# A change to a kernel

A Trainium2 kernel in raw Bass. Each change is traced through the code before it is run; then its result is given, and at the end why.

## The inputs

From the reference program:

~~~python
D_MODEL = 1024
BATCH = 1
SEQ = 256
DEPTH = 2
N_MIXERS = 2
WINDOWS = (128, 512, 2048)
DILATIONS = (1, 4, 16)
N_GROUPS = len(WINDOWS)
N_HEADS = 16
HEAD_DIM = D_MODEL // N_HEADS
ROPE_THETA = 10000.0
POOL_SIZES = (2, 4, 8, 16)
N_POOL_GROUPS = len(POOL_SIZES)
POOL_CH = D_MODEL // N_POOL_GROUPS
D_FF = ((8 * D_MODEL // 3 + 255) // 256) * 256
N_EXPERTS = 8
TOP_K = 2
D_FF_EXPERT = 7 * D_MODEL // 2
MOE_BLOCK = 256
RMS_EPS = 1e-6
MASK_VALUE = -1e30
kernel_name = 'hybrid_dilated_attn_pool_moe_trunk'
_drawn_inputs = setup_inputs
def setup_inputs(seed: int = 0) -> dict:
    key = jax.random.key(seed)
    ks = jax.random.split(key, 16)
    n_even = (DEPTH + 1) // 2
    n_odd = DEPTH // 2
    f32 = jnp.float32
    def nrm(k, shape, fan_in):
        return jax.random.normal(k, shape, f32) * (fan_in ** -0.5)
    def gain(k, shape):
        return 1.0 + 0.1 * jax.random.normal(k, shape, f32)
    return {
        'x': jax.random.normal(ks[0], (BATCH, SEQ, D_MODEL), f32),
        'mix_norm': gain(ks[1], (DEPTH, D_MODEL)),
        'ffn_norm': gain(ks[2], (DEPTH, D_MODEL)),
        'attn_w_qkv': nrm(ks[3], (n_even, D_MODEL, N_GROUPS * 3 * D_MODEL), D_MODEL),
        'attn_w_o': nrm(ks[4], (n_even, D_MODEL, D_MODEL), D_MODEL),
        'pool_w': nrm(ks[5], (n_odd, N_POOL_GROUPS, POOL_CH, POOL_CH), POOL_CH),
        'pool_scale': gain(ks[6], (n_odd, D_MODEL)),
        'dense_w_gate': nrm(ks[7], (n_even, D_MODEL, D_FF), D_MODEL),
        'dense_w_up': nrm(ks[8], (n_even, D_MODEL, D_FF), D_MODEL),
        'dense_w_down': nrm(ks[9], (n_even, D_FF, D_MODEL), D_FF),
        'moe_router': nrm(ks[10], (n_odd, D_MODEL, N_EXPERTS), D_MODEL),
        'moe_w_gate': nrm(ks[11], (n_odd, N_EXPERTS, D_MODEL, D_FF_EXPERT), D_MODEL),
        'moe_w_up': nrm(ks[12], (n_odd, N_EXPERTS, D_MODEL, D_FF_EXPERT), D_MODEL),
        'moe_w_down': nrm(ks[13], (n_odd, N_EXPERTS, D_FF_EXPERT, D_MODEL), D_FF_EXPERT),
        'final_norm': gain(ks[14], (D_MODEL,)),
    }
def setup_inputs(seed=0):
    import zlib
    import numpy as np
    out = dict(_drawn_inputs(seed))
    spreads = {}
    factors = {}
    for name, (base, spread) in spreads.items():
        noise = np.random.default_rng([zlib.crc32(name.encode()), seed]).standard_normal(out[name].shape)
        drawn = base * np.exp(spread * noise) if base else spread * noise
        out[name] = __import__('jax').numpy.asarray(drawn.astype(out[name].dtype))
    for name, factor in factors.items():
        out[name] = (out[name] * factor).astype(out[name].dtype)
    return out
~~~

## The kernel

This version passes the check below. Parts that the changes do not touch are left out, as marked.

~~~python
from contextlib import ExitStack
import concourse.bass as bass
from concourse import mybir
ALU = mybir.AluOpType
ACT = mybir.ActivationFunctionType
AX = mybir.AxisListType
F32 = mybir.dt.float32
F32R = mybir.dt.float32r
I32 = mybir.dt.int32
U32 = mybir.dt.uint32
P = 128
SEQ = 256
TT = SEQ // P
D = 1024
KD = D // P
GROUPS = 3
HEADS = 16
HD = 64
QW = 256
QUARTERS = D // QW
QH = QW // HD
D_FF = 2816
FB = 256
N_FB = D_FF // FB
E = 8
D_FFE = 3584
EB = 512
N_EB = D_FFE // EB
POOL_SIZES = (2, 4, 8, 16)
PG = len(POOL_SIZES)
EPS = 1e-6
MASKED = -1e30
SCALE = HD ** -0.5
UNIT = 2048
RAW = 4
RING = 11
SPLIT = 3
N_QKV = QUARTERS * GROUPS * 3
U_WO = N_QKV
U_DENSE = U_WO + QUARTERS
U_POOL = U_DENSE + 3 * N_FB
U_MOE = U_POOL + 1
UE = 6 * N_EB
N_STEP = HEADS * TT // 2
DENSE_SEQ = []
# ... lines 46 to 50 left out
MOE_SEQ = []
# ... lines 52 to 56 left out
EXPERT_SLOT = [_j % RING for _j in range(2 * RING)]
# ... lines 58 to 65 left out
def is_v(u):
    return u % 3 == 2
# ... lines 68 to 71 left out
PIECES = tuple((n, t) for n in range(2) for t in range(TT))
ORDER = []
# ... lines 74 to 92 left out
START = 1
CONSTS = 16 * 6
EMPTY = SEQ
SCATTER = ((0, 0, 7), (0, 1, 6), (1, 0, 3), (1, 1, 5))
def program(nc, x_in, ffn_norm, pool_scale, router, final_norm, units, expert_units, mask_in, cos_in, sin_in, ident_in, iota_in,
# ... lines 98 to 100 left out
    with ctx:
        def sb(name, shape, dt=F32, scope=ctx):
            return scope.enter_context(nc.sbuf_tensor(name, shape, dt))
        def sem(name):
            return ctx.enter_context(nc.semaphore(name))
# ... lines 106 to 115 left out
        rows = sb("rows", [P, 3, D])
# ... lines 117 to 119 left out
        before = sb("before", [P, TT, SEQ])
# ... lines 121 to 125 left out
        posm = sb("posm", [P, TT, E])
        gate_w = sb("gate_w", [P, TT, E])
# ... lines 128 to 166 left out
        sg = sb("sg", [P, EB])
# ... lines 168 to 170 left out
        pick = sb("pick", [P, TT, P], F32R)
        place = sb("place", [P, SEQ], F32R)
        picked = rows[:, 0, :]
        token_f32 = sb("token_f32", [P, TT, 2])
        token = sb("token", [P, TT, 2], F32R)
        row_of = sb("row_of", [P, 1], U32)
        hn_rows = nc.dram_tensor("hn_rows", (SEQ + 1, D), F32, kind="Internal").ap()
        def hidden_T(b):
            if b < N_EB - 1:
                return hT_hi, hT_lo
            return [half[:, EB:2 * EB].rearrange("p (k s) -> p k s", k=4) for half in (y_hi, y_lo)]
# ... lines 182 to 185 left out
        ps = [ctx.enter_context(nc.psum_tensor(f"bank{n}", [P, 512], F32)) for n in range(8)]
# ... lines 187 to 210 left out
        pooled, pool_scaled, pool_added = sem("pooled"), sem("pool_scaled"), sem("pool_added")
# ... lines 212 to 215 left out
        overs_summed, routed, tie_ready = sem("overs_summed"), sem("routed"), sem("tie_ready")
        pick_ready, gather_ready = sem("pick_ready"), sem("gather_ready")
        xg_hi_ready, xg_lo_ready = sem("xg_hi_ready"), sem("xg_lo_ready")
        silu_ready, h_ready, htr_ready = sem("silu_ready"), sem("h_ready"), sem("htr_ready")
        hT_hi_ready, hT_lo_ready = sem("hT_hi_ready"), sem("hT_lo_ready")
        place_tr, place_ready = sem("place_tr"), sem("place_ready")
        y_hi_ready, y_lo_ready = sem("y_hi_ready"), sem("y_lo_ready")
        token_ready, row_sum_ready, row_of_ready = sem("token_ready"), sem("row_sum_ready"), sem("row_of_ready")
        empty_stored, rows_stored, picked_landed, picked_tr = sem("empty_stored"), sem("rows_stored"), sem("picked_landed"), sem("picked_tr")
        ssq_ready, weighted_ready, out_ready = sem("ssq_ready"), sem("weighted_ready"), sem("out_ready")
        scatter_ready, x_added, out_stored = sem("scatter_ready"), sem("x_added"), sem("out_stored")
        MEMSETS = 2 * E + 2
        block = ctx.enter_context(nc.Block())
        def unit_source(u):
            return units[u].rearrange("p (k n) -> p k n", k=2)
        def expert_source(j, e):
            return expert_units[j, bass.ds(e, 1)].rearrange("a p (k n) -> (a p) k n", k=2)
# ... lines 233 to 236 left out
        def home(u, i=0):
            if u < U_MOE:
                return raw[:, u % RAW, :], raw_landed[u % RAW], 16 * (u // RAW + 1)
            e, j = divmod(u - U_MOE, UE)
            before, uses = ring_uses(j)
            slot = EXPERT_SLOT[j]
            return ring[slot], ring_landed[slot], 16 * (before + 1 + uses * e) + 16 * uses * i
        def split_hi(act, u, i=0):
            where, landed, value = home(u, i)
            act.wait_ge(landed, value)
            if u >= SPLIT:
                act.wait_ge(unit_used, u + 1 - SPLIT + UE * i)
            nc.scalar.activation(w_hi[:, u % SPLIT, :], where, ACT.Copy).then_inc(hi_ready, 1)
        def split_lo(dve, u, i=0):
            dve.wait_ge(hi_ready, u + 1 + UE * i)
            nc.vector.tensor_tensor(w_lo[:, u % SPLIT, :], home(u, i)[0],
                                    w_hi[:, u % SPLIT, :].bitcast(F32), ALU.subtract).then_inc(lo_ready, 1)
# ... lines 254 to 269 left out
                                        ALU.subtract).then_inc(ready, 1)
        def gathers_before(g):
            return 0 if isinstance(g, int) and g == 0 else g - E + 1
        def rstd(m, t):
            return stat[:, m, 6 + t:7 + t]
        def halves(u, at, n):
            return w_hi[:, u % SPLIT, at:at + n], w_lo[:, u % SPLIT, at:at + n]
# ... lines 277 to 284 left out
        def _(sp):
            def load(src, home):
                where, landed, _value = home
                sp.dma_start(where.rearrange("p (k n) -> p k n", k=src.shape[1]), src).then_inc(landed, 16)
            sp.dma_start(ident[:, :], ident_in).then_inc(ident_landed, 16)
            sp.dma_start(x[:, :, :], x_in.rearrange("(t p) d -> p t d", p=P)).then_inc(x_landed, 16)
            for u in range(U_MOE):
                if u == RAW:
                    sp.wait_ge(tie_ready, MEMSETS)
                    for n in range(2):
                        sp.dma_start(hn_rows[EMPTY:EMPTY + 1, n * EB:(n + 1) * EB], sg[0:1, :]).then_inc(empty_stored, 16)
                if u >= RAW:
                    sp.wait_ge(lo_ready, u - RAW + 1)
                load(unit_source(u), home(u))
# ... lines 299 to 303 left out
            for j in range(UE):
# ... lines 305 to 310 left out
                if j == RING - 1:
                    sp.wait_ge(hn_ready, TT)
                    sp.dma_start(hn_rows[0:SEQ, :].rearrange("(t p) d -> p t d", p=P), hn[:, :, :]).then_inc(rows_stored, 16)
                    sp.wait_ge(rows_stored, 16)
                load(expert_source(j, 0), home(U_MOE + j))
            def expert(i, e):
                for j in range(UE):
                    sp.wait_ge(lo_ready, U_MOE + slot_before(j) + 1 + i * UE)
                    load(expert_source(j, e), home(U_MOE + j, i))
            with sp.Fori(1, E) as e:
                expert(e, e)
            sp.wait_ge(routed, 1)
            more = sp.value_load(over_i[0:1, 0:1], min_val=0, max_val=1)
            def store_output():
                for t, ready in ((0, hn_ready), (1, out_ready)):
# ... lines 326 to 337 left out
        def _(pool):
# ... lines 339 to 358 left out
                pool.wait_ge(hnsplit_hi, t + 1)
                nc.gpsimd.tensor_tensor(a_lo[:, t * D:(t + 1) * D], hn[:, t, :], a_hi[:, t * D:(t + 1) * D].bitcast(F32),
                                        ALU.subtract).then_inc(hnsplit_lo, 1)
            pool.wait_ge(empty_stored, 32)
            pool.wait_ge(rows_stored, 16)
            for e in range(1, E):
                pool.wait_ge(row_of_ready, e)
                if e > 1:
                    pool.wait_ge(picked_tr, 2 * (e - 1))
                nc.gpsimd.indirect_dma_start(picked, None, hn_rows[:, :],
                                             bass.IndirectOffsetOnAxis(ap=row_of[:, 0:1], axis=0)).then_inc(picked_landed, 16)
        @block.scalar
        def _(act):
            act.dma_start(gain_col[:, :, :], gain_col_in.rearrange("p (m k) -> p m k", m=4)).then_inc(gains_landed, 16)
            def load_table(func, n=0):
# ... lines 374 to 376 left out
            def root(m):
                act.wait_ge(var_ready, m + 1)
                nc.scalar.activation(stat[:, m, 4:4 + TT], stat[:, m, 2:2 + TT], ACT.Sqrt).then_inc(std_ready, 1)
# ... lines 380 to 383 left out
            def split_all(m, turns):
                for k in range(KD):
                    if k % 2 == 0:
                        act.wait_ge(tr_ready, turns + k // 2 + 1)
                    split_turned(m, k)
# ... lines 389 to 505 left out
            def gather(g):
                for n in range(2):
                    act.wait_ge(gather_ready, 4 * gathers_before(g) + 2 * n + 1)
                    gathered_hi(n)
            def expert(i, last, by_rows):
                at = U_MOE + i * UE
                load_table(ACT.Silu, 1)
                for j, (kind, b, half) in enumerate(MOE_SEQ):
                    if kind == "up" and half == 0:
                        act.wait_ge(unit_used, at + j)
                        act.wait_ge(h_ready, START + i * N_EB + b)
                        nc.scalar.activation(sg[:, :], ps[2 + b % 2][:, :], ACT.Silu).then_inc(silu_ready, 1)
                    if half == 1 and (kind == "gate" and b or kind == "down" and b == N_EB - 2):
                        d = b - 1 if kind == "gate" else b + 1
                        act.wait_ge(htr_ready, START + i * N_EB + d + 1)
                        nc.scalar.activation(hidden_T(d)[0][:, :, :], ps[6][:, :].rearrange("p (k s) -> p k s", k=4), ACT.Copy)\
                            .then_inc(hT_hi_ready, 1)
                    if (kind, b, half) == ("up", 1, 1):
                        act.wait_ge(place_tr, i + 1)
                        nc.scalar.activation(place[:, :], ps[7][:, 0:SEQ], ACT.Copy).then_inc(place_ready, 1)
                    if by_rows and not last and j >= UE - 2:
                        n = j - (UE - 2)
                        act.wait_ge(picked_tr, 2 * i + n + 1)
                        gathered_hi(n)
                    if last and j + 2 == UE - 1:
                        split_last_hi(act, U_MOE + UE - 1, i)
                    elif j and (j + 2 < UE or not last):
                        split_hi(act, U_MOE + j + 2, i)
                for n in range(2):
                    if last and n == 0:
                        act.wait_ge(y_first_ready, (i + 1) // E)
                    else:
                        act.wait_ge(unit_used, at + UE)
                    nc.scalar.activation(y_hi[:, n * 512:(n + 1) * 512], ps[n][:, :], ACT.Copy)\
                        .then_inc(y_hi_ready, 1)
                if not last:
                    if not by_rows:
                        gather(i + 1)
                    split_hi(act, U_MOE + UE + 2, i)
            act.wait_ge(empty_stored, 32)
            def round_of_experts(first):
                gather(first)
                with act.Fori(0, E - 1) as e:
                    expert(e + first, False, first == 0)
                more = None
                if not first:
                    act.wait_ge(routed, 1)
                    more = act.value_load(over_i[0:1, 0:1], min_val=0, max_val=1)
                expert(first + E - 1, True, first == 0)
                load_table(ACT.Sqrt, 2 if first else 0)
                return more
            def finish(first):
                junk = (hn[:, 0, 0:512], sg[:, :], hn[:, 0, 512:D], h[:, :])
                for q, (n, t, _bank) in enumerate(SCATTER):
                    act.wait_ge(x_added, START + 4 * (first + E - 1) + q + 1)
                    nc.scalar.activation(junk[q], x[:, t, n * 512:(n + 1) * 512], ACT.Square, scale=D ** -0.5,
                                         accum_out=ssq[:, n, t:t + 1]).then_inc(ssq_ready, 1)
                root(4)
                act.wait_ge(rstd_ready, 5)
                for n in range(2):
                    cols = slice(n * 512, (n + 1) * 512)
                    act.wait_ge(weighted_ready, n + 1)
                    nc.scalar.activation(hn[:, 1, cols], hn[:, 1, cols], ACT.Copy, scale=rstd(4, 1)).then_inc(out_ready, 1)
# ... lines 569 to 578 left out
        def _(dve):
# ... lines 580 to 605 left out
            def split_all(m, before_these):
                split_turned(m, before_these, range(KD))
# ... lines 608 to 738 left out
                .then_inc(router_ready, 1)
            split_all(2, 2 * KD + QUARTERS)
            dve.wait_ge(consts_landed, CONSTS)
            nc.vector.tensor_copy(token[:, :, :], token_f32[:, :, :]).then_inc(token_ready, 1)
            for q, (n, t) in enumerate(PIECES):
                if n == 0:
                    dve.wait_ge(pooled, 1)
# ... lines 746 to 764 left out
            def chain(instruction):
                steps[0] += 1
                instruction.then_inc(route_step, 1)
                dve.wait_ge(route_step, steps[0])
# ... lines 769 to 795 left out
            def pick_slots(i, first):
                shift = 0 if first == 0 else P
                for t in range(TT):
                    nc.vector.tensor_scalar(pick[:, t, :], iota[:, shift:shift + P], posm[:, t, bass.ds(i - first, 1)],
                                            None, ALU.is_equal).then_inc(pick_ready, 1)
            def picked_lo(i, n):
                dve.wait_ge(xg_hi_ready, 2 * (i + 1) + n + 1)
                nc.vector.tensor_tensor(xg_lo[:, 4 * n:4 * n + 4, :],
                                        ps[(3, 5)[n]][:, :].rearrange("p (k s) -> p k s", k=4),
                                        xg_hi[:, 4 * n:4 * n + 4, :].bitcast(F32), ALU.subtract).then_inc(xg_lo_ready, 1)
            def gather(g):
                for n in range(2):
                    dve.wait_ge(gather_ready, 4 * gathers_before(g) + 2 * n + 2)
                    nc.vector.tensor_copy(xg_lo[:, 4 * n:4 * n + 4, :],
                                          ps[(2, 4)[n]][:, :].rearrange("p (k s) -> p k s", k=4)).then_inc(xg_lo_ready, 1)
            def add_scattered(i, first, q):
                n, t, bank = SCATTER[q]
                dve.wait_ge(scatter_ready, 4 * i + q + 1)
                cols = x[:, t, n * 512:(n + 1) * 512]
                nc.vector.scalar_tensor_tensor(cols, ps[bank][:, :], gate_w[:, t, bass.ds(i - first, 1)], cols,
                                               ALU.mult, ALU.add).then_inc(x_added, 1)
            def expert(i, first, last):
                at = U_MOE + i * UE
                by_rows = first == 0 and not last
                for j, (kind, b, half) in enumerate(MOE_SEQ):
                    if j and MOE_SEQ[j - 1][0] == "up" and MOE_SEQ[j - 1][2] == 1:
                        d = MOE_SEQ[j - 1][1] + i * N_EB
                        dve.wait_ge(unit_used, at + j)
                        dve.wait_ge(silu_ready, d + 1)
                        dve.wait_ge(htr_ready, START + d)
                        nc.vector.tensor_tensor(h[:, :], sg[:, :], ps[4 + MOE_SEQ[j - 1][1] % 2][:, :], ALU.mult)\
                            .then_inc(h_ready, 1)
                    if half == 1 and (kind == "gate" and b or kind == "down" and b == N_EB - 2):
                        d = b - 1 if kind == "gate" else b + 1
                        dve.wait_ge(hT_hi_ready, i * N_EB + d + 1)
                        h_hi, h_lo = hidden_T(d)
                        nc.vector.tensor_tensor(h_lo[:, :, :], ps[6][:, :].rearrange("p (k s) -> p k s", k=4),
                                                h_hi[:, :, :].bitcast(F32), ALU.subtract).then_inc(hT_lo_ready, 1)
                    if (kind, b, half) == ("gate", 3, 0) and not last:
                        dve.wait_ge(place_tr, i + 1)
                        pick_slots(i + 1, first)
                    if (kind, b, half) == ("up", 4, 0) and by_rows:
                        dve.wait_ge(row_sum_ready, i + 1)
                        nc.vector.tensor_scalar(row_of[:, :], ps[7][:, SEQ:SEQ + 1], float(EMPTY), None, ALU.add)\
                            .then_inc(row_of_ready, 1)
                    if by_rows and j >= UE - 2:
                        picked_lo(i, j - (UE - 2))
                    if last and j + 2 == UE - 1:
                        split_last_lo(dve, U_MOE + UE - 1, i, (i + 1) // E)
                    elif j >= 3 and (j + 2 < UE or not last):
                        split_lo(dve, U_MOE + j + 2, i)
                for n in range(2):
                    dve.wait_ge(y_hi_ready, 2 * i + n + 1)
                    cols = slice(n * 512, (n + 1) * 512)
                    nc.vector.tensor_tensor(y_lo[:, cols], ps[n][:, :], y_hi[:, cols].bitcast(F32), ALU.subtract)\
                        .then_inc(y_lo_ready, 1)
                if not last and not by_rows:
                    gather(i + 1)
                if not last:
                    split_lo(dve, U_MOE + UE + 2, i)
                for q in range(len(SCATTER)):
                    add_scattered(i, first, q)
                    if q % 2 and not last:
                        split_lo(dve, U_MOE + UE + 3 + q // 2, i)
            def round_of_experts(first):
                if first:
                    pick_slots(first, first)
                else:
                    split_lo(dve, U_MOE + 1)
                gather(first)
                if not first:
                    split_lo(dve, U_MOE + 2)
                if not first:
                    dve.wait_ge(overs_summed, 1)
                    nc.vector.tensor_scalar(over_i[:, :], ps[7][:, 0:1], 1.0, None, ALU.min).then_inc(routed, 1)
                for j in range(3, 5):
                    split_lo(dve, U_MOE + first * UE + j)
                with dve.Fori(0, E - 1) as e:
                    expert(e + first, first, False)
                more = None
                if not first:
                    dve.wait_ge(routed, 1)
                    more = dve.value_load(over_i[0:1, 0:1], min_val=0, max_val=1)
                expert(first + E - 1, first, True)
                return more
            def finish(first):
                dve.wait_ge(x_added, START + 4 * (first + E))
                for n in range(2):
                    cols = slice(n * 512, (n + 1) * 512)
                    nc.vector.tensor_tensor(hn[:, 1, cols], x[:, 1, cols], rows[:, 2, cols], ALU.mult).then_inc(weighted_ready, 1)
                dve.wait_ge(ssq_ready, 4)
                nc.vector.scalar_tensor_tensor(stat[:, 4, 2:2 + TT], ssq[:, 0, :], EPS, ssq[:, 1, :], ALU.add, ALU.add)\
                    .then_inc(var_ready, 1)
                invert(4)
                for n in range(2):
                    cols = slice(n * 512, (n + 1) * 512)
                    nc.vector.scalar_tensor_tensor(hn[:, 0, cols], x[:, 0, cols], rstd(4, 0), rows[:, 2, cols],
                                                   ALU.mult, ALU.mult).then_inc(hn_ready, 1)
            for counter in (h_ready, hT_lo_ready, x_added, y_lo_ready):
                dve.sem_inc(counter, START)
            pick_slots(0, 0)
            chain(nc.vector.tensor_scalar(far, posm[:, :, :], float(P), None, ALU.is_ge))
# ... lines 898 to 908 left out
        def _(pe):
# ... lines 910 to 1119 left out
            def gather(g):
                for n in range(2):
                    for src, bank in ((a_hi, ps[(3, 5)[n]]), (a_lo, ps[(2, 4)[n]])):
                        for q in range(4):
                            for t in range(TT):
                                c = t * D + (4 * n + q) * P
                                last = nc.tensor.matmul(bank[:, q * P:(q + 1) * P], src[:, c:c + P],
                                                        pick[:, t, :], start=t == 0, stop=t == TT - 1)
                        last.then_inc(gather_ready, 1)
            def turn_hidden(i, b):
                pe.wait_ge(h_ready, START + i * N_EB + b + 1)
                pe.wait_ge(hT_lo_ready, START + i * N_EB + b)
                if b == 0:
                    pe.wait_ge(x_added, START + 4 * i)
                for q in range(4):
                    last = nc.tensor.transpose(ps[6][:, q * P:(q + 1) * P], h[:, q * P:(q + 1) * P], ident[:, :])
                last.then_inc(htr_ready, 1)
            def turn_picked(i):
                pe.wait_ge(picked_landed, 16 * (i + 1))
                for n in range(2):
                    for q in range(4):
                        c = (4 * n + q) * P
                        last = nc.tensor.transpose(ps[(3, 5)[n]][:, q * P:(q + 1) * P], picked[:, c:c + P], ident[:, :])
                    last.then_inc(picked_tr, 1)
            def unit(i, j, last_one, by_rows):
                at = U_MOE + i * UE
                kind, b, half = MOE_SEQ[j]
                u = U_MOE + j
                if kind == "gate" and b == 0:
                    pe.wait_ge(xg_hi_ready, 2 * i + half + 1)
                    pe.wait_ge(xg_lo_ready, 2 * i + half + 1)
                if kind == "gate" and half == 0:
                    if b == 1:
                        pe.wait_ge(x_added, START + 4 * i)
                    elif b:
                        pe.wait_ge(h_ready, START + i * N_EB + b - 1)
                if kind == "down" and half == 0:
                    pe.wait_ge(hT_lo_ready, START + i * N_EB + b + 1)
                    if b == 0:
                        pe.wait_ge(y_lo_ready, START + 2 * i)
                in_parts = last_one and j == UE - 1
                if in_parts:
                    pe.wait_ge(first_lo_ready, (i + 1) // E)
                else:
                    pe.wait_ge(lo_ready, at + j + 1)
                if kind == "down":
                    h_hi, h_lo = hidden_T(b)
                    for k in range(2):
                        if in_parts and k:
                            pe.wait_ge(lo_ready, at + j + 1)
                        for n in range(2):
                            first = b == 0 and half == 0 and k == 0
                            final = b == N_EB - 1 and half == 1 and k == 1
                            last = product(ps[n][:, :], h_hi[:, 2 * half + k, :], h_lo[:, 2 * half + k, :],
                                           halves(u, k * D + n * 512, 512), first, final)
                            if in_parts and k and n == 0:
                                last.then_inc(y_first_ready, 1)
                else:
                    bank = ps[(2 if kind == "gate" else 4) + b % 2]
                    for k in range(4):
                        q = 4 * half + k
                        last = product(bank[:, :], xg_hi[:, q, :], xg_lo[:, q, :], halves(u, k * 512, 512),
                                       q == 0, q == KD - 1)
                last.then_inc(unit_used, 1)
                if kind == "gate" and half == 0 and b:
                    turn_hidden(i, b - 1)
                if (kind, b, half) == ("up", 1, 0):
                    pe.wait_ge(x_added, START + 4 * i)
                    for t in range(TT):
                        last = nc.tensor.transpose(ps[7][:, t * P:(t + 1) * P], pick[:, t, :].bitcast(F32), ident[:, :])
                    last.then_inc(place_tr, 1)
                if (kind, b, half) == ("gate", 4, 0) and by_rows:
                    pe.wait_ge(pick_ready, TT * (i + 2))
                    pe.wait_ge(token_ready, 1)
                    pe.wait_ge(place_ready, i + 1)
                    for t in range(TT):
                        last = nc.tensor.matmul(ps[7][:, SEQ:SEQ + 2], pick[:, t, :], token[:, t, :],
                                                start=t == 0, stop=t == TT - 1)
                    last.then_inc(row_sum_ready, 1)
                if (kind, b, half) == ("up", N_EB - 1, 1) and by_rows:
                    turn_picked(i)
                if (kind, b, half) == ("down", N_EB - 2, 0):
                    turn_hidden(i, N_EB - 1)
            def scatter(i, last_one):
                pe.wait_ge(place_ready, i + 1)
                for q, (n, t, bank) in enumerate(SCATTER):
                    if t == 0:
                        pe.wait_ge(y_lo_ready, START + 2 * i + n + 1)
                    if q == 2 and not last_one:
                        pe.wait_ge(xg_hi_ready, 2 * i + 4)
                        pe.wait_ge(xg_lo_ready, 2 * i + 4)
                    cols = slice(n * 512, (n + 1) * 512)
                    nc.tensor.matmul(ps[bank][:, :], place[:, t * P:(t + 1) * P], y_hi[:, cols], start=True, stop=False)
                    nc.tensor.matmul(ps[bank][:, :], place[:, t * P:(t + 1) * P], y_lo[:, cols], start=False, stop=True)\
                        .then_inc(scatter_ready, 1)
            def expert(i, first, last_one):
                by_rows = first == 0 and not last_one
                for j in range(1, UE):
                    unit(i, j, last_one, by_rows)
                if not last_one:
                    if not by_rows:
                        pe.wait_ge(pick_ready, TT * (i + 2))
                        gather(i + 1)
                    unit(i + 1, 0, False, False)
                scatter(i, last_one)
            def round_of_experts(first):
                pe.wait_ge(pick_ready, TT * (first + 1))
                if first:
                    pe.wait_ge(x_added, START + 4 * first)
                pe.wait_ge(hnsplit_hi, TT)
                pe.wait_ge(hnsplit_lo, TT)
                gather(first)
                if not first:
                    pe.wait_ge(over_ready, 1)
                    nc.tensor.matmul(ps[7][:, 0:1], ones[:, :], over[:, 0:1], start=True, stop=True)\
                        .then_inc(overs_summed, 1)
                unit(first, 0, False, False)
                with pe.Fori(0, E - 1) as e:
                    expert(e + first, first, False)
                expert(first + E - 1, first, True)
# ... lines 1240 to 1248 left out
def shape_constants():
# ... lines 1250 to 1257 left out
        rows = slice(t * P, (t + 1) * P)
# ... lines 1259 to 1271 left out
    ident = np.eye(P, dtype=np.float32)
    iota = np.tile(np.arange(SEQ, dtype=np.float32), (P, 1))
    before = np.triu(np.ones((SEQ, SEQ), np.float32), 1)
    token = np.repeat(np.arange(SEQ, dtype=np.float32)[:, None] - EMPTY, 2, axis=1)
    return order, dict(mask_in=mask, cos_in=cos, sin_in=sin, ident_in=ident, iota_in=iota,
                       before_in=before, poolmat_in=pool, inv_count_in=inv_count, token_in=np.ascontiguousarray(token))
INPUTS = ("x", "mix_norm", "ffn_norm", "attn_w_qkv", "attn_w_o", "pool_w", "pool_scale", "dense_w_gate",
# ... lines 1279 to 1299 left out
    for j, (kind, b, half) in enumerate(MOE_SEQ):
# ... lines 1301 to 1306 left out
def kernel(**inputs):
# ... lines 1308 to 1325 left out
    args = [nc.dram_tensor(f"in_{name}", a.shape, mb.dt.from_np(a.dtype), kind="ExternalInput").ap()
            for name, a in arrays.items()]
    args.append(nc.dram_tensor("out_0", (SEQ, D), F32, kind="ExternalOutput").ap())
# ... lines 1329 to 1334 left out
~~~

## The check

Each version is built for the chip and then run in the instruction-level simulator with its race detector on. The run must end, and the outputs must be finite and agree with the reference within bounds. A version can fail by a data race, a semaphore race, a deadlock, NaN or inf, wrong values, a read of memory that it has not written, or a refusal by the build. The simulator fills memory that was never written with NaN and refuses most reads of bytes that still belong to an earlier tile.

## Change 1, to the kernel above

~~~diff
--- before.py
+++ after.py
@@ -172,9 +172,13 @@
         place = sb("place", [P, SEQ], F32R)
         picked = rows[:, 0, :]
         token_f32 = sb("token_f32", [P, TT, 2])
-        token = sb("token", [P, TT, 2], F32R)
+        slot_info = sb("slot_info", [P, TT, E, 4], F32R)
         row_of = sb("row_of", [P, 1], U32)
-        hn_rows = nc.dram_tensor("hn_rows", (SEQ + 1, D), F32, kind="Internal").ap()
+        target = sb("target", [P, 1], U32)
+        slot_gate = sb("slot_gate", [P, 2])
+        y_rows = rows[:, 1, :]
+        hn_rows = nc.dram_tensor("hn_rows", (SEQ + P, D), F32, kind="Internal").ap()
+        sums = nc.dram_tensor("sums", (SEQ + P, D), F32, kind="Internal").ap()
         def hidden_T(b):
             if b < N_EB - 1:
                 return hT_hi, hT_lo
@@ -220,6 +224,8 @@
         hT_hi_ready, hT_lo_ready = sem("hT_hi_ready"), sem("hT_lo_ready")
         place_tr, place_ready = sem("place_tr"), sem("place_ready")
         y_hi_ready, y_lo_ready = sem("y_hi_ready"), sem("y_lo_ready")
+        y_scaled, kept_ready, scattered, x_back = sem("y_scaled"), sem("kept_ready"), sem("scattered"), sem("x_back")
+        info_hi_ready, scatter_done = sem("info_hi_ready"), sem("scatter_done")
         token_ready, row_sum_ready, row_of_ready = sem("token_ready"), sem("row_sum_ready"), sem("row_of_ready")
         empty_stored, rows_stored, picked_landed, picked_tr = sem("empty_stored"), sem("rows_stored"), sem("picked_landed"), sem("picked_tr")
         ssq_ready, weighted_ready, out_ready = sem("ssq_ready"), sem("weighted_ready"), sem("out_ready")
@@ -270,6 +276,8 @@
                                         ALU.subtract).then_inc(ready, 1)
         def gathers_before(g):
             return 0 if isinstance(g, int) and g == 0 else g - E + 1
+        def placed_before(i):
+            return i - E + 1
         def rstd(m, t):
             return stat[:, m, 6 + t:7 + t]
         def halves(u, at, n):
@@ -289,10 +297,11 @@
             sp.dma_start(ident[:, :], ident_in).then_inc(ident_landed, 16)
             sp.dma_start(x[:, :, :], x_in.rearrange("(t p) d -> p t d", p=P)).then_inc(x_landed, 16)
             for u in range(U_MOE):
-                if u == RAW:
+                if u == 2 * RAW:
                     sp.wait_ge(tie_ready, MEMSETS)
-                    for n in range(2):
-                        sp.dma_start(hn_rows[EMPTY:EMPTY + 1, n * EB:(n + 1) * EB], sg[0:1, :]).then_inc(empty_stored, 16)
+                    for table in (hn_rows, sums):
+                        for n in range(2):
+                            sp.dma_start(table[EMPTY:EMPTY + P, n * EB:(n + 1) * EB], sg[:, :]).then_inc(empty_stored, 16)
                 if u >= RAW:
                     sp.wait_ge(lo_ready, u - RAW + 1)
                 load(unit_source(u), home(u))
@@ -311,7 +320,9 @@
                 if j == RING - 1:
                     sp.wait_ge(hn_ready, TT)
                     sp.dma_start(hn_rows[0:SEQ, :].rearrange("(t p) d -> p t d", p=P), hn[:, :, :]).then_inc(rows_stored, 16)
-                    sp.wait_ge(rows_stored, 16)
+                    sp.wait_ge(pool_added, 4)
+                    sp.dma_start(sums[0:SEQ, :].rearrange("(t p) d -> p t d", p=P), x[:, :, :]).then_inc(rows_stored, 16)
+                    sp.wait_ge(rows_stored, 32)
                 load(expert_source(j, 0), home(U_MOE + j))
             def expert(i, e):
                 for j in range(UE):
@@ -319,6 +330,8 @@
                     load(expert_source(j, e), home(U_MOE + j, i))
             with sp.Fori(1, E) as e:
                 expert(e, e)
+            sp.wait_ge(scattered, 16 * (E - 1))
+            sp.dma_start(x[:, :, :], sums[0:SEQ, :].rearrange("(t p) d -> p t d", p=P)).then_inc(x_back, 16)
             sp.wait_ge(routed, 1)
             more = sp.value_load(over_i[0:1, 0:1], min_val=0, max_val=1)
             def store_output():
@@ -359,14 +372,19 @@
                 pool.wait_ge(hnsplit_hi, t + 1)
                 nc.gpsimd.tensor_tensor(a_lo[:, t * D:(t + 1) * D], hn[:, t, :], a_hi[:, t * D:(t + 1) * D].bitcast(F32),
                                         ALU.subtract).then_inc(hnsplit_lo, 1)
-            pool.wait_ge(empty_stored, 32)
-            pool.wait_ge(rows_stored, 16)
+            pool.wait_ge(empty_stored, 64)
+            pool.wait_ge(rows_stored, 32)
             for e in range(1, E):
-                pool.wait_ge(row_of_ready, e)
+                pool.wait_ge(row_of_ready, e + 1)
                 if e > 1:
                     pool.wait_ge(picked_tr, 2 * (e - 1))
                 nc.gpsimd.indirect_dma_start(picked, None, hn_rows[:, :],
                                              bass.IndirectOffsetOnAxis(ap=row_of[:, 0:1], axis=0)).then_inc(picked_landed, 16)
+                pool.wait_ge(y_scaled, START + 2 * e)
+                nc.gpsimd.indirect_dma_start(sums[:, :], bass.IndirectOffsetOnAxis(ap=target[:, 0:1], axis=0),
+                                             y_rows, None, compute_op=ALU.add).then_inc(scattered, 16)
+                pool.wait_ge(scattered, 16 * e)
+                pool.sem_inc(scatter_done, 1)
         @block.scalar
         def _(act):
             act.dma_start(gain_col[:, :, :], gain_col_in.rearrange("p (m k) -> p m k", m=4)).then_inc(gains_landed, 16)
@@ -520,8 +538,8 @@
                         act.wait_ge(htr_ready, START + i * N_EB + d + 1)
                         nc.scalar.activation(hidden_T(d)[0][:, :, :], ps[6][:, :].rearrange("p (k s) -> p k s", k=4), ACT.Copy)\
                             .then_inc(hT_hi_ready, 1)
-                    if (kind, b, half) == ("up", 1, 1):
-                        act.wait_ge(place_tr, i + 1)
+                    if (kind, b, half) == ("up", 1, 1) and (last or not by_rows):
+                        act.wait_ge(place_tr, placed_before(i) + 1)
                         nc.scalar.activation(place[:, :], ps[7][:, 0:SEQ], ACT.Copy).then_inc(place_ready, 1)
                     if by_rows and not last and j >= UE - 2:
                         n = j - (UE - 2)
@@ -536,13 +554,20 @@
                         act.wait_ge(y_first_ready, (i + 1) // E)
                     else:
                         act.wait_ge(unit_used, at + UE)
+                    if by_rows and not last:
+                        if n == 0:
+                            act.wait_ge(kept_ready, 3 * i + 3)
+                            act.wait_ge(scatter_done, START + i)
+                        nc.scalar.activation(y_rows[:, n * 512:(n + 1) * 512], ps[n][:, :], ACT.Copy,
+                                             scale=slot_gate[:, 0:1]).then_inc(y_scaled, 1)
+                        continue
                     nc.scalar.activation(y_hi[:, n * 512:(n + 1) * 512], ps[n][:, :], ACT.Copy)\
                         .then_inc(y_hi_ready, 1)
                 if not last:
                     if not by_rows:
                         gather(i + 1)
                     split_hi(act, U_MOE + UE + 2, i)
-            act.wait_ge(empty_stored, 32)
+            act.wait_ge(empty_stored, 64)
             def round_of_experts(first):
                 gather(first)
                 with act.Fori(0, E - 1) as e:
@@ -557,7 +582,7 @@
             def finish(first):
                 junk = (hn[:, 0, 0:512], sg[:, :], hn[:, 0, 512:D], h[:, :])
                 for q, (n, t, _bank) in enumerate(SCATTER):
-                    act.wait_ge(x_added, START + 4 * (first + E - 1) + q + 1)
+                    act.wait_ge(x_added, START + 4 * first + q + 1)
                     nc.scalar.activation(junk[q], x[:, t, n * 512:(n + 1) * 512], ACT.Square, scale=D ** -0.5,
                                          accum_out=ssq[:, n, t:t + 1]).then_inc(ssq_ready, 1)
                 root(4)
@@ -739,7 +764,6 @@
                 .then_inc(router_ready, 1)
             split_all(2, 2 * KD + QUARTERS)
             dve.wait_ge(consts_landed, CONSTS)
-            nc.vector.tensor_copy(token[:, :, :], token_f32[:, :, :]).then_inc(token_ready, 1)
             for q, (n, t) in enumerate(PIECES):
                 if n == 0:
                     dve.wait_ge(pooled, 1)
@@ -810,10 +834,15 @@
                                           ps[(2, 4)[n]][:, :].rearrange("p (k s) -> p k s", k=4)).then_inc(xg_lo_ready, 1)
             def add_scattered(i, first, q):
                 n, t, bank = SCATTER[q]
-                dve.wait_ge(scatter_ready, 4 * i + q + 1)
+                dve.wait_ge(scatter_ready, 4 * placed_before(i) + q + 1)
                 cols = x[:, t, n * 512:(n + 1) * 512]
                 nc.vector.scalar_tensor_tensor(cols, ps[bank][:, :], gate_w[:, t, bass.ds(i - first, 1)], cols,
                                                ALU.mult, ALU.add).then_inc(x_added, 1)
+            def slots_known(i):
+                dve.wait_ge(row_sum_ready, i + 1)
+                nc.vector.tensor_scalar(row_of[:, :], ps[7][:, SEQ:SEQ + 1], token_f32[:, 0, 1:2], None, ALU.add)\
+                    .then_inc(row_of_ready, 1)
+                nc.vector.tensor_reduce(slot_gate[:, 1:2], ps[7][:, SEQ + 1:SEQ + 3], AX.X, ALU.add).then_inc(kept_ready, 1)
             def expert(i, first, last):
                 at = U_MOE + i * UE
                 by_rows = first == 0 and not last
@@ -832,27 +861,38 @@
                         nc.vector.tensor_tensor(h_lo[:, :, :], ps[6][:, :].rearrange("p (k s) -> p k s", k=4),
                                                 h_hi[:, :, :].bitcast(F32), ALU.subtract).then_inc(hT_lo_ready, 1)
                     if (kind, b, half) == ("gate", 3, 0) and not last:
-                        dve.wait_ge(place_tr, i + 1)
+                        if by_rows:
+                            dve.wait_ge(row_sum_ready, i + 1)
+                        else:
+                            dve.wait_ge(place_tr, placed_before(i) + 1)
                         pick_slots(i + 1, first)
+                    if (kind, b, half) == ("gate", 4, 0) and by_rows:
+                        dve.wait_ge(scatter_done, START + i)
+                        nc.vector.tensor_copy(target[:, :], row_of[:, :]).then_inc(kept_ready, 1)
+                        nc.vector.tensor_copy(slot_gate[:, 0:1], slot_gate[:, 1:2]).then_inc(kept_ready, 1)
                     if (kind, b, half) == ("up", 4, 0) and by_rows:
-                        dve.wait_ge(row_sum_ready, i + 1)
-                        nc.vector.tensor_scalar(row_of[:, :], ps[7][:, SEQ:SEQ + 1], float(EMPTY), None, ALU.add)\
-                            .then_inc(row_of_ready, 1)
+                        dve.wait_ge(kept_ready, 3 * i + 3)
+                        slots_known(i + 1)
                     if by_rows and j >= UE - 2:
                         picked_lo(i, j - (UE - 2))
                     if last and j + 2 == UE - 1:
                         split_last_lo(dve, U_MOE + UE - 1, i, (i + 1) // E)
                     elif j >= 3 and (j + 2 < UE or not last):
                         split_lo(dve, U_MOE + j + 2, i)
+                if by_rows:
+                    for j in range(2, 5):
+                        split_lo(dve, U_MOE + UE + j, i)
+                    return
                 for n in range(2):
-                    dve.wait_ge(y_hi_ready, 2 * i + n + 1)
+                    dve.wait_ge(y_hi_ready, 2 * placed_before(i) + n + 1)
                     cols = slice(n * 512, (n + 1) * 512)
                     nc.vector.tensor_tensor(y_lo[:, cols], ps[n][:, :], y_hi[:, cols].bitcast(F32), ALU.subtract)\
                         .then_inc(y_lo_ready, 1)
-                if not last and not by_rows:
+                if not last:
                     gather(i + 1)
-                if not last:
                     split_lo(dve, U_MOE + UE + 2, i)
+                elif not first:
+                    dve.wait_ge(x_back, 16)
                 for q in range(len(SCATTER)):
                     add_scattered(i, first, q)
                     if q % 2 and not last:
@@ -866,10 +906,19 @@
                 if not first:
                     split_lo(dve, U_MOE + 2)
                 if not first:
+                    nc.vector.tensor_copy(slot_info[:, :, :, 1], gate_w[:, :, :]).then_inc(info_hi_ready, 1)
+                    for c in (0, 3):
+                        nc.vector.tensor_tensor(slot_info[:, :, :, c], token_f32[:, :, 0:1].to_broadcast([P, TT, E]),
+                                                posm[:, :, :], ALU.subtract).then_inc(token_ready, 1)
+                    dve.wait_ge(info_hi_ready, 1)
+                    nc.vector.tensor_tensor(slot_info[:, :, :, 2], gate_w[:, :, :], slot_info[:, :, :, 1].bitcast(F32),
+                                            ALU.subtract).then_inc(token_ready, 1)
                     dve.wait_ge(overs_summed, 1)
                     nc.vector.tensor_scalar(over_i[:, :], ps[7][:, 0:1], 1.0, None, ALU.min).then_inc(routed, 1)
                 for j in range(3, 5):
                     split_lo(dve, U_MOE + first * UE + j)
+                if not first:
+                    slots_known(0)
                 with dve.Fori(0, E - 1) as e:
                     expert(e + first, first, False)
                 more = None
@@ -879,7 +928,7 @@
                 expert(first + E - 1, first, True)
                 return more
             def finish(first):
-                dve.wait_ge(x_added, START + 4 * (first + E))
+                dve.wait_ge(x_added, START + 4 * (first + 1))
                 for n in range(2):
                     cols = slice(n * 512, (n + 1) * 512)
                     nc.vector.tensor_tensor(hn[:, 1, cols], x[:, 1, cols], rows[:, 2, cols], ALU.mult).then_inc(weighted_ready, 1)
@@ -891,7 +940,7 @@
                     cols = slice(n * 512, (n + 1) * 512)
                     nc.vector.scalar_tensor_tensor(hn[:, 0, cols], x[:, 0, cols], rstd(4, 0), rows[:, 2, cols],
                                                    ALU.mult, ALU.mult).then_inc(hn_ready, 1)
-            for counter in (h_ready, hT_lo_ready, x_added, y_lo_ready):
+            for counter in (h_ready, hT_lo_ready, x_added, y_lo_ready, y_scaled, scatter_done):
                 dve.sem_inc(counter, START)
             pick_slots(0, 0)
             chain(nc.vector.tensor_scalar(far, posm[:, :, :], float(P), None, ALU.is_ge))
@@ -1126,11 +1175,11 @@
                                 last = nc.tensor.matmul(bank[:, q * P:(q + 1) * P], src[:, c:c + P],
                                                         pick[:, t, :], start=t == 0, stop=t == TT - 1)
                         last.then_inc(gather_ready, 1)
-            def turn_hidden(i, b):
+            def turn_hidden(i, b, main):
                 pe.wait_ge(h_ready, START + i * N_EB + b + 1)
                 pe.wait_ge(hT_lo_ready, START + i * N_EB + b)
-                if b == 0:
-                    pe.wait_ge(x_added, START + 4 * i)
+                if b == 0 and not main:
+                    pe.wait_ge(x_added, START + 4 * placed_before(i))
                 for q in range(4):
                     last = nc.tensor.transpose(ps[6][:, q * P:(q + 1) * P], h[:, q * P:(q + 1) * P], ident[:, :])
                 last.then_inc(htr_ready, 1)
@@ -1141,7 +1190,15 @@
                         c = (4 * n + q) * P
                         last = nc.tensor.transpose(ps[(3, 5)[n]][:, q * P:(q + 1) * P], picked[:, c:c + P], ident[:, :])
                     last.then_inc(picked_tr, 1)
-            def unit(i, j, last_one, by_rows):
+            def slot_sums(i):
+                pe.wait_ge(token_ready, 3)
+                for t in range(TT):
+                    last = nc.tensor.matmul(ps[7][:, SEQ:SEQ + 4], pick[:, t, :],
+                                            slot_info[:, t, bass.ds(i, 1), :].rearrange("p a c -> p (a c)"),
+                                            start=t == 0, stop=t == TT - 1)
+                last.then_inc(row_sum_ready, 1)
+            def unit(i, j, last_one, main):
+                by_rows = main and not last_one
                 at = U_MOE + i * UE
                 kind, b, half = MOE_SEQ[j]
                 u = U_MOE + j
@@ -1149,14 +1206,16 @@
                     pe.wait_ge(xg_hi_ready, 2 * i + half + 1)
                     pe.wait_ge(xg_lo_ready, 2 * i + half + 1)
                 if kind == "gate" and half == 0:
-                    if b == 1:
-                        pe.wait_ge(x_added, START + 4 * i)
-                    elif b:
+                    if b == 1 and not main:
+                        pe.wait_ge(x_added, START + 4 * placed_before(i))
+                    elif b > 1:
                         pe.wait_ge(h_ready, START + i * N_EB + b - 1)
                 if kind == "down" and half == 0:
                     pe.wait_ge(hT_lo_ready, START + i * N_EB + b + 1)
-                    if b == 0:
-                        pe.wait_ge(y_lo_ready, START + 2 * i)
+                    if b == 0 and main:
+                        pe.wait_ge(y_scaled, START + 2 * i)
+                    elif b == 0:
+                        pe.wait_ge(y_lo_ready, START + 2 * placed_before(i))
                 in_parts = last_one and j == UE - 1
                 if in_parts:
                     pe.wait_ge(first_lo_ready, (i + 1) // E)
@@ -1182,29 +1241,30 @@
                                        q == 0, q == KD - 1)
                 last.then_inc(unit_used, 1)
                 if kind == "gate" and half == 0 and b:
-                    turn_hidden(i, b - 1)
-                if (kind, b, half) == ("up", 1, 0):
-                    pe.wait_ge(x_added, START + 4 * i)
+                    turn_hidden(i, b - 1, main)
+                if (kind, b, half) == ("up", 1, 0) and not by_rows:
+                    if main:
+                        pe.wait_ge(row_of_ready, E)
+                        pe.wait_ge(kept_ready, 3 * (E - 1) + 1)
+                    else:
+                        pe.wait_ge(x_added, START + 4 * placed_before(i))
                     for t in range(TT):
                         last = nc.tensor.transpose(ps[7][:, t * P:(t + 1) * P], pick[:, t, :].bitcast(F32), ident[:, :])
                     last.then_inc(place_tr, 1)
                 if (kind, b, half) == ("gate", 4, 0) and by_rows:
                     pe.wait_ge(pick_ready, TT * (i + 2))
-                    pe.wait_ge(token_ready, 1)
-                    pe.wait_ge(place_ready, i + 1)
-                    for t in range(TT):
-                        last = nc.tensor.matmul(ps[7][:, SEQ:SEQ + 2], pick[:, t, :], token[:, t, :],
-                                                start=t == 0, stop=t == TT - 1)
-                    last.then_inc(row_sum_ready, 1)
+                    pe.wait_ge(row_of_ready, i + 1)
+                    pe.wait_ge(kept_ready, 3 * i + 1)
+                    slot_sums(i + 1)
                 if (kind, b, half) == ("up", N_EB - 1, 1) and by_rows:
                     turn_picked(i)
                 if (kind, b, half) == ("down", N_EB - 2, 0):
-                    turn_hidden(i, N_EB - 1)
+                    turn_hidden(i, N_EB - 1, main)
             def scatter(i, last_one):
-                pe.wait_ge(place_ready, i + 1)
+                pe.wait_ge(place_ready, placed_before(i) + 1)
                 for q, (n, t, bank) in enumerate(SCATTER):
                     if t == 0:
-                        pe.wait_ge(y_lo_ready, START + 2 * i + n + 1)
+                        pe.wait_ge(y_lo_ready, START + 2 * placed_before(i) + n + 1)
                     if q == 2 and not last_one:
                         pe.wait_ge(xg_hi_ready, 2 * i + 4)
                         pe.wait_ge(xg_lo_ready, 2 * i + 4)
@@ -1213,19 +1273,20 @@
                     nc.tensor.matmul(ps[bank][:, :], place[:, t * P:(t + 1) * P], y_lo[:, cols], start=False, stop=True)\
                         .then_inc(scatter_ready, 1)
             def expert(i, first, last_one):
-                by_rows = first == 0 and not last_one
+                main = first == 0
                 for j in range(1, UE):
-                    unit(i, j, last_one, by_rows)
+                    unit(i, j, last_one, main)
                 if not last_one:
-                    if not by_rows:
+                    if not main:
                         pe.wait_ge(pick_ready, TT * (i + 2))
                         gather(i + 1)
-                    unit(i + 1, 0, False, False)
-                scatter(i, last_one)
+                    unit(i + 1, 0, False, main)
+                if last_one or not main:
+                    scatter(i, last_one)
             def round_of_experts(first):
                 pe.wait_ge(pick_ready, TT * (first + 1))
                 if first:
-                    pe.wait_ge(x_added, START + 4 * first)
+                    pe.wait_ge(x_added, START + 4)
                 pe.wait_ge(hnsplit_hi, TT)
                 pe.wait_ge(hnsplit_lo, TT)
                 gather(first)
@@ -1233,7 +1294,10 @@
                     pe.wait_ge(over_ready, 1)
                     nc.tensor.matmul(ps[7][:, 0:1], ones[:, :], over[:, 0:1], start=True, stop=True)\
                         .then_inc(overs_summed, 1)
-                unit(first, 0, False, False)
+                unit(first, 0, False, first == 0)
+                if not first:
+                    pe.wait_ge(routed, 1)
+                    slot_sums(0)
                 with pe.Fori(0, E - 1) as e:
                     expert(e + first, first, False)
                 expert(first + E - 1, first, True)
@@ -1272,7 +1336,7 @@
     ident = np.eye(P, dtype=np.float32)
     iota = np.tile(np.arange(SEQ, dtype=np.float32), (P, 1))
     before = np.triu(np.ones((SEQ, SEQ), np.float32), 1)
-    token = np.repeat(np.arange(SEQ, dtype=np.float32)[:, None] - EMPTY, 2, axis=1)
+    token = np.stack([np.arange(SEQ, dtype=np.float32) - EMPTY, np.arange(SEQ, dtype=np.float32) % P + EMPTY], axis=1)
     return order, dict(mask_in=mask, cos_in=cos, sin_in=sin, ident_in=ident, iota_in=iota,
                        before_in=before, poolmat_in=pool, inv_count_in=inv_count, token_in=np.ascontiguousarray(token))
 INPUTS = ("x", "mix_norm", "ffn_norm", "attn_w_qkv", "attn_w_o", "pool_w", "pool_scale", "dense_w_gate",
~~~

### Trace

1. The diff, in order.
   - SBUF/DRAM: `token` gives way to `slot_info` [P,2,8,4]. New are `target`, `slot_gate`, `y_rows` = `rows[:, 1, :]` and DRAM `sums`; `hn_rows` grows to 384 rows.
   - Six semaphores are new. `placed_before(i)` = i-7.
   - SP: four zero stores from all of `sg`, now at u = 8; `x` stored to `sums`; `sums` loaded back into `x`.
   - Pool: an accumulating scatter per main expert but the last, then `scatter_done`.
   - ACT: `place` only outside main non-last experts; scaled `y_rows` there; `finish` counts.
   - DVE: `slots_known`, `target`/`slot_gate` copies, early return with three splits, `slot_info` fills, new counts.
   - PE: `slot_sums` in ps[7][:, 256:260]; changed waits; scatter only for the last main expert or the overflow round.
   - Host: `token` column 1 becomes p+256.

2. Slot arithmetic. Column 0 holds token-256-posm. For occupied slot s the one-hot sum is token-256-s, and `row_of` adds s+256, giving token. An empty slot gives 256+s, at most 383, within 384 rows. Columns 1 and 2 hold the gate's high and low parts, and the reduce over SEQ+1:SEQ+3 reads exactly those. Column 3 pads the width to four and is written too. All 128 target rows are distinct, which answers the Trainium skill's warning that repeated indices in one accumulating scatter lose additions.

3. `slot_info` producers. DVE copies column 1, fills 0 and 3, waits `info_hi_ready` 1, then fills 2. The last three increment `token_ready`, and `slot_sums` waits for 3. `over_i` reads ps[7][:, 0:1] before `routed`, and PE waits `routed` 1 before `slot_sums(0)` writes bank 7. PE reaches that wait after unit 0, which needs only the gather and the first split, so no cycle forms.

4. `kept_ready` and `row_of_ready`. `slots_known(0)` leaves them at 1 and 1. Trip i=0 adds two copies (3), then `slots_known(1)` makes 4 and 2. Trip 3 starts at 10 and 4; its copies reach 12 = 3i+3. Trip 6 ends at 22 and 8. The last expert's PE waits are `row_of_ready` E = 8 and `kept_ready` 22, both reached. `slot_sums(i+1)` waits 3i+1, so DVE has finished reading bank 7.

5. Can the DVE copies read stale `row_of` or `slot_gate[:, 1:2]`? They are written in the previous trip, with many DVE operations and cross-engine waits between, such as `htr_ready`, which follows a PE wait on a later `h_ready`. The Trainium skill reports that one intervening DVE operation already removes the stale read. For i≥1, `scatter_done` START+i also follows Pool's `row_of_ready` i+1. The adjacent pair `target`, `slot_gate[:, 0:1]` has no mutual dependence.

6. Overwrites around the scatter. Pool at e=1 waits `row_of_ready` 2, gathers expert 1's rows, then waits `y_scaled` 3, from ACT's two writes for expert 0. ACT had waited `kept_ready` 3, covering `target` and the gate. Pool waits `scattered` 16, then raises `scatter_done` to 2. In trip 1 DVE waits for 2 before changing `target`, and ACT waits for 2 before changing `y_rows`. At e=7 the values are 8, 15, 112 and 8. `row_of` is overwritten in trip i only after the previous gather landed, was turned and preceded that scatter. Successive accumulates to `sums` are separated by full completion counts, as the skill requires.

7. Mixed semaphore writers. DVE adds START to `y_scaled` and `scatter_done`. ACT adds to the former only after `kept_ready` 3, later in DVE's stream; Pool adds after `y_scaled` 3. Thus the initial increment is ordered first.

8. Pick and place. `pick_slots(i+1)` waits `row_sum_ready` i+1, after PE's last use of expert i's pick. No transpose is needed for experts 0..6. For i=7 `placed_before` is 0: `place_tr` 1, `place_ready` 1, `y_hi_ready` 1 and 2, `y_lo_ready` 2 and 3, `scatter_ready` 1..4. For i=8 the offset is 1, giving `x_added` START+4. Round-two `pick_ready` is 18: eight main picks plus one, times two.

9. Waits dropped with `x_added` in main. Gate b=1 writes bank 3, whose turned rows are read by ACT and DVE; gate b=0 half 1 already waited for both `xg` counts at 2i+2. `turn_hidden(i,0)` still waits `hT_lo_ready` START+7i, which frees bank 6. Down b=0 waits `y_scaled` START+2i before banks 0 and 1; for i=7 that is 15, exactly reached. The high halves of `y_hi`/`y_lo` used for hidden block 6 are now free earlier, but PE reads them in experts 0..6 only in that block's products, which precede the next turn.

10. DVE's early return splits UE+2, UE+3 and UE+4, the set split before. UE+4 needs ACT's next-trip split at j=2, which needs `unit_used` through next j=1. That unit's inputs are already prepared by `picked_lo` and UE+1. ACT's tail waits only on work that is finished without this split. No circular wait appears.

11. `x` round trip. SP waits `pool_added` 4 and `hn_ready` 2, stores `x`, and waits `rows_stored` 32. It reloads after `scattered` 112; DVE waits `x_back` 16 before the last additions. SP has issued all seven looped weight loads first, so DVE and PE can finish. `finish` with first=0 expects START+1..START+4; with first=8 it expects START+33..START+36, equal to four plus 32. The increments of `pool_added` are not printed; four pieces fit the count.

12. `y_rows` shares `rows` part 1. Its load and earlier readers are left out; part 2 remains the final norm. Main expert 0 writes part 1 after normalisation and routing, so an earlier norm or pool scale user would be finished through that dependency chain.

13. The zero source. Previously only `sg[0:1, :]` was read; now all of `sg` is. The clearing line is left out, so its partition range cannot be confirmed. ACT's first printed MoE use waits `empty_stored` 64, and both printed waiters moved from 32 to 64. Does u = 8 create a cycle? `tie_ready` concerns memsets whose code is omitted; the printed wait shows no dependence on later units.

14. Legality. The scatter comes from Pool, the engine the skill names for accumulation and indirect DMA. ACT and DVE read PSUM as F32 and write SBUF. The PE moving slice is four adjacent F32R values. SBUF grows by about 256 bytes plus small tiles; no total can be formed.

15. Weighing. No printed fault survives. The riskiest new access is the accumulating scatter from `y_rows` through `target`; `act.wait_ge(scatter_done, START + i)` and its DVE twin close it. The remaining doubts are the unseen extent of `sg`'s memset and the unseen earlier use of `rows` part 1. A pass is forecast.

Verdict before the run: it passes the check (chance of passing: 76 in 100).

### Result

The version passed the check. It also gave the right result on a Trainium2 chip.

## Why change 1 passed

A near version failed with a data race:

~~~text
PsumBankConflict: PSUM bank conflict (core 0): PE WRITE(bank7) and the earlier DVE READ(bank7) both use PSUM bank 7, partitions 0-31, and nothing orders them: the earlier instruction is DVE instruction #473 and engine PE is only synchronized with DVE instructions through #472.
Prior Instruction I-3682 : DVE TensorScalarPtr wait:S[overs_summed]>=1 out=[dt.int32@over_i_set:[[1, 128], [1, 1]]] in=[dt.float32@bank7_set:[[512, 128], [1, 1]], 1] op0=AluOpType.min reverse0=False op1=AluOpType.bypass reverse1=False apply_transpose=False is_tensor_scalar_addr=False is_scalar_tensor_tensor=False is_tensor_tensor_scan=False negate_second_output=False  update:S[routed]++1
[cut]
~~~

From that version to this one (the hunks that bear on the fault; 7 others are left out):

~~~diff
--- before.py
+++ after.py
@@ -1292,4 +1297,5 @@
                 unit(first, 0, False, first == 0)
                 if not first:
+                    pe.wait_ge(routed, 1)
                     slot_sums(0)
                 with pe.Fori(0, E - 1) as e:
~~~

The place that could most easily have broken is bank 7 before the first expert. DVE reads column 0 there, `nc.vector.tensor_scalar(over_i[:, :], ps[7][:, 0:1], ...)`, and PE then runs `slot_sums(0)`, writing columns 256 to 259 of the same bank. The columns are disjoint, but the message decides by bank and partitions, and the Trainium skill says the same: guard by bank and quadrant, not by address.

`slot_sums` itself waits only for `token_ready` 3. DVE issues the third increment just before the `over_i` read, so that wait most likely explains the message: PE synchronised through #472, while #473 is the read that updates `routed`. The near version lacked `pe.wait_ge(routed, 1)` in front of `slot_sums(0)`. That line waits for the increment attached to the read, so the write follows it.

It closes no cycle: DVE's read needs `overs_summed`, which PE's earlier matmul posts. Later `slot_sums(i + 1)` calls wait for `row_of_ready` i+1 and `kept_ready` 3i+1, the counts posted by the two bank 7 reads in `slots_known(i)`. The near run stopped at this conflict, so it shows nothing about the other differences.

The trace in hindsight. The forecast was right. Step 3 decided it: it names the `over_i` read of bank 7, the wait for `routed` 1 and the write behind it, and excludes a cycle. Step 4 covers the later bank 7 handovers; its counts 12, 22 and 8 recount correctly. Steps 11, 12 and 13 leaned on left-out lines: the `pool_added` increments, earlier use of `rows` part 1, and the extent of the clearing of `sg`. The pass shows no fault from any of them in this run.

To carry over. When a new PE write is placed in a PSUM bank that another engine has just read, find what orders the write behind that last read, such as a wait on the increment attached to it. A count posted by the instruction before it leaves the pair unordered, even on disjoint columns.
